# A change to a kernel

A Trainium2 kernel in Tile. Each change is traced through the code before it is run; then its result is given, and at the end why.

## The inputs

From the reference program:

~~~python
D_MODEL = 1024
BATCH = 1
SEQ = 512
DEPTH = 1
D_MIX = D_MODEL
HEAD_DIM = 64
ATTN_HEADS = (D_MIX // 2) // HEAD_DIM
ATTN_DIM = ATTN_HEADS * HEAD_DIM
CONV_DIM = D_MIX - ATTN_DIM
CONV_K = 3
IDX_HEADS = 8
IDX_DIM = 64
IDX_SCALE = (IDX_DIM ** -0.5) * (IDX_HEADS ** -0.5)
TOPK_KEYS_MAX = 256
QUERY_BLOCK = 128
ROPE_THETA = 500000.0
ROPE_DIM = HEAD_DIM // 4
N_EXPERTS = 64
TOP_K_EXPERTS = 8
EXPERT_DIM = 256
SHARED_DIM = 256
ROUTED_SCALE = 2.5
DISPATCH_BLOCK = 128
EPS = 1e-6
IN_SPLITS = (CONV_DIM, CONV_DIM, CONV_DIM, ATTN_DIM, ATTN_DIM, ATTN_DIM,
             IDX_HEADS * IDX_DIM, IDX_DIM, IDX_HEADS)
IN_COLS = sum(IN_SPLITS)
DEPTH_2 = 2
CHUNK = 64
Q_BLOCK = 128
N_MIXERS = 2
N_A = (DEPTH_2 + 1) // 2
N_B = DEPTH_2 // 2
MLA_HEADS = 8
MLA_NOPE = 128
MLA_ROPE = 64
MLA_V = 128
MLA_Q_RANK = 384
MLA_KV_RANK = 256
MLA_IN = MLA_Q_RANK + MLA_KV_RANK + MLA_ROPE
ROPE_THETA_2 = 10000.0
DIFF_HEADS = 8
DIFF_HEAD_DIM = 64
DIFF_V = 2 * DIFF_HEAD_DIM
def setup_inputs(seed=0):
    out = dict(first_inputs(seed))
    for name, value in second_inputs(seed + 1).items():
        if name != "x":
            out[name + "_2"] = value
    return out
def setup_inputs(seed=0):
    import zlib
    import numpy as np
    out = dict(_drawn_inputs(seed))
    spreads = {}
    factors = {'q_norm_g': 8.0,
     'k_norm_g': 8.0,
     'kidx_norm_g': 5.12,
     'mla_g_q_2': 8.0,
     'mla_g_kv_2': 8.0,
     'diff_lam_k1_2': 2.908,
     'diff_lam_q2_2': 56.472,
     'diff_lam_k2_2': 200.0,
     'diff_g_sub_2': 70.75}
    for name, (base, spread) in spreads.items():
        noise = np.random.default_rng([zlib.crc32(name.encode()), seed]).standard_normal(out[name].shape)
        drawn = base * np.exp(spread * noise) if base else spread * noise
        out[name] = __import__('jax').numpy.asarray(drawn.astype(out[name].dtype))
    for name, factor in factors.items():
        out[name] = (out[name] * factor).astype(out[name].dtype)
    return out
~~~

## The kernel

This version passes the check below. Parts that the changes do not touch are left out, as marked.

~~~python
import math
from contextlib import ExitStack, contextmanager
import numpy as np
import concourse.bass as bass
import concourse.tile as tile
from concourse import mybir
from concourse.bass import IndirectOffsetOnAxis
from concourse._compat import with_exitstack
F32 = mybir.dt.float32
F32R = mybir.dt.float32r
BF16 = mybir.dt.bfloat16
I32 = mybir.dt.int32
AF = mybir.ActivationFunctionType
OP = mybir.AluOpType
AX = mybir.AxisListType
PSUM = bass.MemoryType.PSUM
DRAM = bass.MemoryType.DRAM
S = 512
D = 1024
NT = 4
HEADS = 8
NE = 64
CAP = 128
DFF = 2816
ALPHA = 4.0 ** 0.25
LAMBDA_INIT = 0.8 - 0.6 * math.exp(-0.3)
# ... lines 27 to 32 stand in the diff
NR=3; RQ=3; RV=2
NF=7
BU=1
ADA='aaaaaaaa'
# ... lines 37 to 60 left out
class _Stream:
    def __init__(self, k, jobs, raw=4, ahead=1):
        self.k, self.jobs = k, jobs
        self.raw, self.ahead = raw, ahead
# ... lines 65 to 98 left out
    def _split(self):
        i = self.ns
        kind = self.jobs[i][1]
        if kind:
            t, n, v = self.rawt.pop(i)
            H, L = self.k.slot(F32R, "wh"), self.k.slot(F32R, "wl")
# ... lines 105 to 118 left out
    def get(self, joint=False):
# ... lines 120 to 133 left out
        H, L, n, v = self.hl.pop(i)
# ... lines 135 to 156 left out
class _K:
    def __init__(self, ctx, tc, a, out):
# ... lines 159 to 162 left out
        self.work = ctx.enter_context(tc.tile_pool(name="work", bufs=4))
        self.psum = ctx.enter_context(tc.tile_pool(name="psum", bufs=8, space=PSUM))
        self.dram = ctx.enter_context(tc.tile_pool(name="dram", bufs=1, space=DRAM))
# ... lines 166 to 170 left out
    def slot(self, dt=F32, name="s", shape=None):
        t = self.heap.tile([128, 2048], dt, name=name, tag="h")
        return t
    def ps(self):
        return self.psum.tile([128, 512], F32, name="b", tag="b")
    def sm(self, shape, name, dt=F32, bufs=None):
        return self.small.tile(shape, dt, name=name, bufs=bufs)
    def t2k(self, name="t2k"):
        return self.work.tile([128, 512], F32, name=name, tag="t2k")
# ... lines 180 to 183 left out
    def split(self, H, L, x, scale=None):
        nc = self.nc
        if scale is None:
            nc.scalar.activation(H, x, AF.Copy)
            nc.vector.tensor_tensor(out=L, in0=x, in1=H.bitcast(F32), op=OP.subtract)
        else:
            nc.scalar.activation(H, x, AF.Copy, scale=scale)
            nc.vector.scalar_tensor_tensor(L, x, scale, H.bitcast(F32), op0=OP.mult, op1=OP.subtract)
    def mm3(self, ps, s, m, start, stop):
        mm = self.nc.tensor.matmul
        mm(ps, s[0], m[1], start=start, stop=False)
        mm(ps, s[1], m[0], start=False, stop=False)
        mm(ps, s[0], m[0], start=False, stop=stop)
# ... lines 197 to 199 left out
        V = self.nc.vector
# ... lines 201 to 222 left out
    def bcast_row(self, ap, n, name, pool=None, eng=None):
        t = (pool or self.const).tile([128, n], F32, name=name)
        src = bass.AP(tensor=ap.tensor, offset=ap.offset, ap=[[0, 128], [1, n]])
        (eng or self.nc.scalar).dma_start(out=t, in_=src)
        return t
    def trs(self, H, L, srcs, scale=None):
        n = len(srcs)
        ps = self.ps()
# ... lines 231 to 242 left out
    def proj(self, hT, nk, tiles, n=512, hook=None, w=None):
        ps = [self.ps() for _ in range(NT)]
# ... lines 245 to 256 left out
    def by_tile(self, part, done, early=()):
# ... lines 258 to 260 left out
        for tt in range(NT):
            pss = part(tt)
# ... lines 263 to 294 left out
        w, ps = self.head.pop(0)
        self.cols(xT, w, ps, slice(256, 512))
        return ps
    def chunks(self, name, n):
        t = {}
        def f(kc, cnt=1):
# ... lines 301 to 303 left out
            H, L = t[j]
# ... lines 305 to 310 left out
        for tt in range(NT):
# ... lines 312 to 318 left out
    def tok_tiles(self, name):
        t = [self.slot(F32, name) for _ in range(2)]
        return lambda tt: t[tt // 2][:, (tt % 2) * 1024:(tt % 2) * 1024 + 1024]
# ... lines 322 to 332 left out
    def plan_attn(self):
        head = self.plan_win(3072)
        j = self.plan_ada([2, 0]) + head[:1] + self.plan_ada([3, 1])
        first = head[1:] + self.plan_win(3584, 72) + self.plan_win(2048) + self.plan_win(1536)
        first += self.plan_win(2560)
        rest = self.plan_ada([8, 9, 6, 7, 4, 5, 10, 11])
# ... lines 339 to 346 left out
        V = self.nc.vector
# ... lines 348 to 351 left out
        V.tensor_tensor(out=A, in0=t[:, :, 0:16], in1=bc(cc), op=OP.mult)
        V.tensor_tensor(out=B[:, :, 0:8], in0=t[:, :, 8:16], in1=bc(ss[:, 0:8]), op=OP.mult)
        V.tensor_tensor(out=B[:, :, 8:16], in0=t[:, :, 0:8], in1=bc(ss[:, 8:16]), op=OP.mult)
        V.tensor_tensor(out=t[:, :, 0:16], in0=A, in1=B, op=OP.add)
    def rope_tables(self):
        nc, V = self.nc, self.nc.vector
# ... lines 358 to 364 left out
        V.tensor_tensor(out=ang, in0=pf[:, :, None].to_broadcast([128, NT, 8]),
                        in1=inv[:, None, :].to_broadcast([128, NT, 8]), op=OP.mult)
# ... lines 367 to 370 left out
        r, rest = ang, 2 * math.pi
# ... lines 372 to 385 left out
        V.tensor_tensor(out=ra, in0=ra, in1=r, op=OP.max)
# ... lines 387 to 396 left out
    def heads_T(self, dst, ps, g=None, scale=None):
        nc, V = self.nc, self.nc.vector
# ... lines 399 to 406 left out
        def put(tt, t):
            H, L = dst(0, 4)
            q = slice(tt * 128, tt * 128 + 128)
            self.trs(H[:, :, q], L[:, :, q], [t[:, c * 128:c * 128 + 128] for c in range(4)], scale)
        for tt in range(NT):
# ... lines 412 to 428 left out
    def attn_block(self):
        nc, V, a, st = self.nc, self.nc.vector, self.a, self.st
# ... lines 431 to 434 left out
        st.raw, st.ahead = 2, 1
        st.pump(0)
        X = self.tok_tiles("x")
        xin = a["x"][0].rearrange("(t p) d -> p t d", p=128)
        for tt in range(NT):
# ... lines 440 to 449 left out
        st.raw = 6
# ... lines 451 to 453 left out
        for tt in range(NT):
# ... lines 455 to 477 left out
        def turn(n):
            for tt in range(NT):
                H, L = hT(4 * n, 4)
# ... lines 481 to 515 left out
        self.A2, self.gate2 = rows[1][:, :1024], rows[1][:, 1024:]
        todo = [8, 9, 6, 7, 4, 5, 10, 11]
        wait = []
        def ada_sum():
            n, t = wait.pop(0)
# ... lines 521 to 542 left out
        def ada_work():
            for i, n in enumerate(todo):
# ... lines 545 to 574 left out
                wait.append((n, t))
# ... lines 576 to 623 left out
        work = lambda qt: wk[:, (qt - 1) * 512:(qt - 1) * 512 + (qt + 1) * 128]
# ... lines 625 to 671 left out
        st.raw = RQ
        self.todo.insert(0, self.heads_T(qT, self.proj(hT, 8, (0, 4), hook=ada_feed), gain["q_norm_g"], gcol["q_norm_g"]))
        st.raw = RV
        vt = self.chunks("v", 4)
        ps = self.proj(hT, 8, (0, 4), hook=ada_feed)
        for tt in range(NT):
# ... lines 678 to 713 left out
        st.raw, st.ahead = 2, 1
# ... lines 715 to 724 left out
        def value(h, pT):
# ... lines 726 to 731 left out
            H, L = mixa(h // 2)
# ... lines 733 to 749 left out
        st.raw, st.ahead = 3, 1
# ... lines 751 to 807 left out
        for _ in fill or ():
            pass
    def soft_exp(self, ps, nk, name, bufs):
        nc, V = self.nc, self.nc.vector
        nm = self.sm([128, 1], "nm", bufs=4)
        V.tensor_reduce(nm, ps[:, :nk], AX.X, OP.max, negate=True)
        p = self.sm([128, 512], name, bufs=bufs)
        sm = self.sm([128, 1], "sum", bufs=6)
        nc.scalar.activation(p[:, :nk], ps[:, :nk], AF.Exp, bias=nm, accum_out=sm)
        return p, sm
    def attend(self, heads, logits, value, fill=None, n=0, bufs=3, ready=None):
        V = self.nc.vector
# ... lines 820 to 822 left out
        def B(h, qt):
            pr[h, qt] = self.soft_exp(lg.pop((h, qt)), (qt + 1) * 128, "p", bufs)
# ... lines 825 to 830 left out
        def E(h, qt):
            if qt == 0:
                pT[h] = [self.slot(F32R, x).rearrange("p (a b) -> p a b", b=512) for x in ("pth", "ptl")]
            self.place(pT[h], qt, pr.pop((h, qt))[0])
        def F(h, qt):
            if qt == NT - 1:
                value(h, pT.pop(h))
        self.pipeline([(h, qt) for h in heads for qt in range(NT)], [(A, 0), (B, 1), (C, 2), (F, 4), (E, 3)], fill, n, ready)
    def to_T1(self, X, hT, tt):
        for j in range(2):
            H, L = hT(4 * j, 4)
            q = slice(tt * 128, tt * 128 + 128)
            self.trs(H[:, :, q], L[:, :, q],
                     [X(tt)[:, (4 * j + i) * 128:(4 * j + i) * 128 + 128] for i in range(4)])
    def moe_units(self):
        cap = lambda r: next(c for e, c in CAPS if r < e)
        u = [((r,), (128,)) for r in range(FIX)]
# ... lines 848 to 857 stand in the diff
            for m in range(len(ranks)):
                ops.append(("up", u, m))
                if q:
                    ops.append(q.pop(0))
            q += [("down", u, m) for m in range(len(ranks))]
        return ops + q
    def plan_moe(self):
# ... lines 865 to 871 left out
        def weight(nms, k, r, ks):
            def f():
                if r < FIX:
                    v = [a[nm][0, r].rearrange("(p k) n -> p k n", k=k)[:, ks] for nm in nms]
                else:
                    if r not in regs:
                        regs[r] = self.nc.sync.value_load(self.perm[0:1, r:r + 1], min_val=0, max_val=NE - 1)
                    v = [a[nm][0, bass.ds(regs[r], 1)].rearrange("e (p k) n -> p (e k) n", k=k)[:, ks] for nm in nms]
                return v if len(v) > 1 else v[0]
            return f() if r < FIX else f
        ops = self.moe_ops()
        for i, (op, u, m) in enumerate(ops):
            r = units[u][0][m]
            if op == "up":
                j += [(weight(("w1", "w3"), 8, r, slice(4 * h, 4 * h + 4)), True) for h in range(2)]
                if i == 1:
                    j.append((kp(a["ws2"][0], 2), True))
            else:
                j.append((weight(("w2",), 2, r, slice(0, 2)), None))
        return j
    def moe_begin(self, hT):
        q = slice(0, 256)
        def f():
            self.st.raw, self.st.ahead = 4, 1
# ... lines 896 to 904 left out
    def moe_consts(self):
        nc, V, a, P = self.nc, self.nc.vector, self.a, self.outer
        tmp = self.t2k()
        io = tmp[:, 0:256].bitcast(I32)
        nc.gpsimd.iota(io, pattern=[[1, 256]], base=0, channel_multiplier=0)
        self.iota_b = P.tile([128, 256], BF16, name="iota_b")
# ... lines 911 to 915 left out
        self.before = P.tile([128, 128], BF16, name="before")
        V.tensor_scalar(self.before, self.iota_b[:, :128], self.pid, None, OP.is_gt)
        self.ident_b = P.tile([128, 128], BF16, name="ident_b")
# ... lines 919 to 935 left out
        self.idc = P.tile([128, NT, 3], BF16, name="idc")
        V.tensor_copy(self.idc[:, :, 0], self.pid.to_broadcast([128, NT]))
        for tt in range(NT):
            V.memset(self.idc[:, tt, 1:2], float(tt * 128))
        V.memset(self.idc[:, :, 2:3], 1.0)
        self.acc = self.dram.tile([S + CAP, D], F32, name="acc")
    def moe_pads(self):
        nc, V = self.nc, self.nc.vector
# ... lines 944 to 948 left out
        w, n, ps = self.head[i]
# ... lines 950 to 952 left out
    def moe_block(self, hT, h2d, x1d):
        nc, V, a, st = self.nc, self.nc.vector, self.a, self.st
        st.raw, st.ahead = MOE_RAW, 0
        late = slice(256, 512)
        self.moe_cols(hT, 0, late)
        units = self.moe_units()
        blocks = [(ranks, b, rows) for ranks, nb in units for b, rows in enumerate(nb)]
        NB = len(blocks)
        iota_b, pid, before, ident_b, ones = self.iota_b, self.pid, self.before, self.ident_b, self.ones
        rb, tie, evb, slot_row, idc = self.rb, self.tie, self.evb, self.slot_row, self.idc
        ms = self.slot(F32, "ms")
        dummy = self.sm([128, 1], "dummy", bufs=1)
        nc.scalar.activation(dummy, pid, AF.Sigmoid)
        rt = self.t2k()[:NE]
        nc.scalar.activation(rt, self.head[0][2][:NE], AF.Copy)
        st.pump(st.ns)
        st.more()
        acc = self.acc
        Mb = self.const.tile([128, NT, NE], BF16, name="Mb")
        Mp = self.const.tile([128, NT, NE], BF16, name="Mp")
        pos = self.const.tile([128, NT, NE], F32, name="pos")
        pos_b = self.const.tile([128, NT, NE], BF16, name="pos_b")
# ... lines 975 to 978 left out
        self.perm = self.const.tile([1, NE], I32, name="perm")
        ig = self.const.tile([128, NB], I32, name="ig")
        isc = self.const.tile([128, NB], I32, name="isc")
        isc2 = self.const.tile([64, NB], I32, name="isc2")
        gt = self.const.tile([128, NB], F32, name="gt")
        def pack(v, g, tmp):
            rest = g
            for i in range(3):
                V.tensor_copy(v[:, :, :, i], rest)
                if i < 2:
                    r2 = tmp[i]
                    V.tensor_tensor(out=r2, in0=rest, in1=v[:, :, :, i], op=OP.subtract)
                    rest = r2
        def tables(c, ig, is_):
            n = c.shape[1]
            tk = self.sm([128, 8], "tk")[:, :n]
            nv = self.sm([128, 8], "nv")[:, :n]
            V.tensor_tensor(out=tk, in0=c[:, :, 0], in1=c[:, :, 1], op=OP.add)
            V.tensor_scalar(nv, c[:, :, 2], -1.0, 1.0, OP.mult, OP.add)
            V.scalar_tensor_tensor(ig, nv, 4096.0, tk, op0=OP.mult, op1=OP.add)
            V.scalar_tensor_tensor(is_, nv, slot_row, tk, op0=OP.mult, op1=OP.add)
        def gates(c, gt):
# ... lines 1001 to 1012 stand in the diff
                                in0=iota_b[:, None, b * 128:b * 128 + w].to_broadcast([128, NT, w]),
                                in1=pos_b[:, :, r + m:r + m + 1].to_broadcast([128, NT, w]), op=OP.is_equal)
        def cut(i):
            return max(c for c in cuts if c <= i), min(c for c in cuts if c > i)
        def table_step(i):
# ... lines 1018 to 1022 left out
            for tt in range(NT):
                nc.tensor.matmul(pend[0][:, (i - lo) * 3:(i - lo) * 3 + 3], masks[i][:, tt], idc[:, tt],
# ... lines 1025 to 1027 left out
            if i + 1 == hi:
# ... lines 1029 to 1031 left out
                tables(c[:, :n], ig[:, lo:hi], isc[:, lo:hi])
                V.tensor_copy(isc2[:, lo:hi], isc[64:, lo:hi])
                if lo:
                    gate_end(i, pend[0])
# ... lines 1036 to 1041 stand in the diff
            for tt in range(NT):
                nc.tensor.matmul(ps[:, o:o + 3 * n], P[:, tt], vals[:, tt, r:r + n].rearrange("p n c -> p (n c)"),
                                 start=tt == 0, stop=tt == NT - 1)
        def gate_end(i, ps):
            lo, hi = cut(i)
            n = hi - lo
            c = self.sm([128, 8, 3], "tg")
            src = ps[:, 32:80].rearrange("p (n c) -> p n c", c=6)
            V.tensor_copy(c[:64, :n], src[:64, :n, 0:3])
            x = lo
            while x < hi:
                y = x
                while y < hi and len(blocks[y][0]) == len(blocks[x][0]):
                    y += 1
                s = 3 * (len(blocks[x][0]) - 1)
                V.tensor_copy(c[64:, x - lo:y - lo], src[64:, x - lo:y - lo, s:s + 3])
                x = y
            gates(c[:, :n], gt[:, lo:hi])
        nt = [0]
        def table_upto(n):
            while nt[0] < min(n, NB):
                table_step(nt[0])
                nt[0] += 1
        def gather(x, idx):
            nc.gpsimd.indirect_dma_start(out=x, out_offset=None, in_=h2d,
                                         in_offset=IndirectOffsetOnAxis(ap=idx, axis=0),
                                         bounds_check=S - 1, oob_is_err=False)
        def scatter(o, idx):
            nc.gpsimd.indirect_dma_start(out=acc, out_offset=IndirectOffsetOnAxis(ap=idx, axis=0),
                                         in_=o, in_offset=None, compute_op=OP.add)
        xg = self.tok_tiles("xg")
        ng = [0]
        def gather_upto(n):
            while ng[0] < min(n, NB):
                i = ng[0]
                table_upto(min(c for c in cuts if c > i))
                ranks, _, rows = blocks[i]
                rows += 64 * (len(ranks) - 1)
                gather(xg(i % 4)[:rows], ig[:rows, i:i + 1])
                ng[0] += 1
        te = lambda x: x.rearrange("p (t e) -> p t e", e=NE)
        def route():
# ... lines 1084 to 1087 left out
            sc, bz, wk, _ = [te(ms[:, i * 256:i * 256 + 256]) for i in range(4)]
# ... lines 1089 to 1167 left out
        def shared():
# ... lines 1169 to 1175 left out
            def act(f, pg, pu):
                sg = self.t2k()
                nc.scalar.activation(sg, pg, AF.Silu)
                V.tensor_tensor(out=sg, in0=sg, in1=pu, op=OP.mult)
                self.split(*sT(f), sg)
# ... lines 1181 to 1189 left out
        def shared_down():
# ... lines 1191 to 1193 left out
            for tt in range(NT):
                q = slice(tt * 128, tt * 128 + 128)
                o = sh[:, (tt % 2) * 1024:(tt % 2) * 1024 + 1024]
                for n in range(2):
                    ps = self.ps()
                    c = slice(n * 512, n * 512 + 512)
                    for f in range(2):
                        H, L = sT(f)
# ... lines 1202 to 1208 left out
        work = shared()
        for j, n in enumerate(route()):
# ... lines 1211 to 1213 left out
            for _ in range(n):
                next(work, None)
        for _ in work:
            pass
        def xpose(x):
            t = self.slot(F32R, "xet")
            xv = x.rearrange("p (d k) -> p k d", k=8)
            for j in range(2):
                self.trs(t[:, j * 512:j * 512 + 512].rearrange("p (a b) -> p a b", b=128),
                         t[:, 1024 + j * 512:1536 + j * 512].rearrange("p (a b) -> p a b", b=128),
                         [xv[:, 4 * j + i] for i in range(4)])
            r = lambda t: t.rearrange("p (a b) -> p a b", b=128)
            return r(t[:, :1024]), r(t[:, 1024:])
        def up(ps, xT, w, half):
            o = ps.rearrange("p (m n) -> p m n", m=2)
            for kk in range(4):
                kc = 4 * half + kk
                self.mm3(o, (xT[0][:, kc], xT[1][:, kc]), (w[0][:, :, kk], w[1][:, :, kk]), kc == 0, kc == 7)
        def act(sg, ps, rows):
            nc.scalar.activation(sg[rows, :256], ps[rows, :256], AF.Silu)
            V.tensor_tensor(out=sg[rows, 256:], in0=sg[rows, :256], in1=ps[rows, 256:], op=OP.mult)
        def act_t(sg):
            av = sg[:, 256:].rearrange("p (f k) -> p k f", k=2)
            t = self.small.tile([128, 256], F32, name="aet", bufs=4)
            ps = self.ps()
            for f in range(2):
                self.tr(ps[:, f * 128:f * 128 + 128], av[:, f])
            nc.scalar.activation(t, ps[:, :256], AF.Copy)
            return t
        def down(aT, w, gate, o, rows):
            for n in range(2):
                ps = self.ps()
                c = slice(n * 512, n * 512 + 512)
                for f in range(2):
                    nc.tensor.matmul(ps, aT[:, f * 128:f * 128 + 128], w[:, f, c], start=f == 0, stop=f == 1)
                if n:
# ... lines 1250 to 1255 stand in the diff
        st.raw, st.ahead = LR, LA
        ops = self.moe_ops()
        xT, sgs, aTs, outs, ready = {}, {}, {}, {}, []
        half = []
        def transpose_in(u):
            if u < len(units):
                for b in range(first[u], first[u + 1]):
                    xT[b] = xpose(xg(b % 4))
        def acts(u, m, pss):
            ranks, nb = units[u]
            rows = slice(64 * m, 64 * m + 64) if len(ranks) > 1 else slice(0, 128)
            if m == 0:
                sgs[u] = [self.t2k("sg") for _ in nb]
            for sg, ps in zip(sgs[u], pss):
                act(sg, ps, rows)
            if m + 1 == len(ranks):
                ready.append(u)
        def acts_t():
            for u in ready:
                aTs[u] = [act_t(sg) for sg in sgs.pop(u)]
            ready.clear()
        def overflow():
            W = 96
# ... lines 1279 to 1286 left out
            for (e, c0), (_, c1) in zip(CAPS, CAPS[1:]):
# ... lines 1288 to 1292 left out
            cn = self.sm([NE, 4], "cn", bufs=1)
            V.tensor_copy(cn, psq[:NE, 0:4])
            fl = self.sm([NE, NB4], "fl", bufs=1)
# ... lines 1296 to 1301 stand in the diff
            tot = self.sm([128, NB4 + 1], "tot", bufs=1)
            V.memset(tot, 0.0)
            for b in range(NB4):
                V.tensor_tensor(out=tot[:, b + 1:b + 2], in0=tot[:, b:b + 1], in1=psf[:, NB4 + b:NB4 + b + 1], op=OP.add)
            pl = self.sm([NE, NB4], "pl", bufs=1)
# ... lines 1307 to 1313 stand in the diff
            V.tensor_copy(col[:, 0], cn[:, 2:3].to_broadcast([NE, 128]))
            V.tensor_copy(col[:, 1], pid[:NE].to_broadcast([NE, 128]))
# ... lines 1316 to 1321 stand in the diff
                                     start=b == 0, stop=b == NB4 - 1)
            ll = self.const.tile([128, 3, W + 1], F32, name="ll")
            V.memset(ll, 0.0)
            V.tensor_copy(ll[:, :, 0:W], lst[:, 0:3 * W].rearrange("p (a b) -> p a b", b=W))
            li = self.const.tile([128, 1], I32, name="li")
            nov = self.const.tile([128, 1], I32, name="nov")
# ... lines 1328 to 1342 stand in the diff
                for tt in range(NT):
                    nc.scalar.dma_start(out=X(tt), in_=x1d[tt * 128:tt * 128 + 128])
                self.mla_consts()
            if op == "up":
                bs = range(first[u], first[u + 1])
                table_upto(min(nt[0] + 2, ng[0] + 10))
                for i in range(nt[0], min(nt[0] + 2, ng[0] + 12, NB)):
# ... lines 1350 to 1352 left out
                pss = [self.ps() for _ in bs]
                for b, ps in zip(bs, pss):
                    up(ps, xT[b], w, 0)
                acts_t()
                w = st.get(True)
                for b, ps in zip(bs, pss):
                    up(ps, xT[b], w, 1)
                if m + 1 == len(ranks):
                    transpose_in(u + 1)
                    gather_upto(first[min(u + 2, len(units))] + 3)
                acts(u, m, pss)
            else:
                if u in ready:
# ... lines 1366 to 1371 stand in the diff
                        if not half:
                            t = self.slot(F32, "eo")
                            half.extend([t[:, 1024:], t[:, :1024]])
                        outs[u].append(half.pop())
                for b, n in enumerate(nb):
# ... lines 1377 to 1458 stand in the diff
        self.row(t[:, D:], b, l * D, D)
        return t[:, :D], t[:, D:]
    def ln_half(self, X, lst, tt, n):
        if n == 0:
            lst[tt] = self.sm([128, 2, 6], "ln_st", bufs=4)
        self.nc.vector.bn_stats(lst[tt][:, n], X(tt)[:, n * 512:n * 512 + 512])
    def ln(self, y, st, g, b):
        V = self.nc.vector
# ... lines 1467 to 1469 left out
        V.scalar_tensor_tensor(y, y, mv[:, 0:1], g, op0=OP.subtract, op1=OP.mult)
        V.scalar_tensor_tensor(y, y, r, b, op0=OP.mult, op1=OP.add)
    def ln_done(self, X, rows, add, out):
        hT, save = out
        lst = {}
        def half(tt, ps, n):
            add(tt, ps, n)
            self.ln_half(X, lst, tt, n)
        def f(tt, *pss):
            for i, ps in enumerate(pss):
                half(tt, ps, 2 - len(pss) + i)
            self.ln(X(tt), lst[tt], *rows)
# ... lines 1482 to 1488 left out
    def reload(self, d):
        Y = self.tok_tiles("y")
        for tt in range(NT):
# ... lines 1492 to 1494 left out
        V = self.nc.vector
# ... lines 1496 to 1499 left out
    def out_proj(self, mix, X, rows, out, early):
        V = self.nc.vector
# ... lines 1502 to 1504 left out
        _, done = self.ln_done(X, rows, add, out)
        ws = [self.st.get() for _ in range(2)]
        self.by_tile(lambda tt: [self.part(mix, self.ps(), tt, [(4, w)]) for w in ws], done, [early] if early else ())
    def rope_f(self, t, tab):
        V = self.nc.vector
        G = t.shape[1]
        A = self.t2k()[:, :G * 64].rearrange("p (g d) -> p g d", d=64)
        bc = lambda x: x[:, None, :].to_broadcast([128, G, x.shape[1]])
        V.tensor_tensor(out=A[:, :, 0:32], in0=t[:, :, 32:64], in1=bc(tab[:, 64:96]), op=OP.mult)
        V.tensor_tensor(out=A[:, :, 32:64], in0=t[:, :, 0:32], in1=bc(tab[:, 96:128]), op=OP.mult)
        V.tensor_tensor(out=t, in0=t, in1=bc(tab[:, 0:64]), op=OP.mult)
        V.tensor_tensor(out=t, in0=t, in1=A, op=OP.add)
    def plan_mla(self):
# ... lines 1518 to 1522 left out
        j.append((uq[:, :, :, 128:192], True))
        for i in range(4):
            hs = slice(2 * i, 2 * i + 2)
            j.append(([uq[:, :, hs, 0:128], uk[:, :, hs, :]], True))
        return j + self.plan_sq(a["mla_w_o_2"][0])
    def mla_consts(self):
        nc, a = self.nc, self.a
        gq = self.slot(F32, "gq")
        self.row(gq[:, 0:384], a["mla_g_q_2"], 0, 384)
        self.row(gq[:, 384:640], a["mla_g_kv_2"], 0, 256)
        tab = gq[:, 640:1152].rearrange("p (t n) -> p t n", n=128)
        nc.scalar.dma_start(out=tab, in_=a["rope_m"])
        cm = gq[:, 1152:1280]
        nc.scalar.dma_start(out=cm, in_=a["cmask"])
# ... lines 1537 to 1543 stand in the diff
        ck = self.slot(F32R, "ck").rearrange("p (a b) -> p a b", b=512)
        def cT(kc, cnt=1):
            if kc < 4:
                return cT4(kc, cnt)
# ... lines 1548 to 1552 left out
        def compress(tt, ps, ps2):
            sv = self.sm([128, 4], "mla_sv")
            for i, src in enumerate((ps[:, 0:384], ps[:, 384:512], ps2[:, 0:128])):
                j = self.t2k()
                nc.scalar.activation(j[:, :src.shape[1]], src, AF.Square, accum_out=sv[:, i:i + 1])
# ... lines 1558 to 1560 left out
            t, t2 = self.t2k(), self.t2k()
# ... lines 1562 to 1569 left out
            for c0, src, n in ((0, t, 4), (4, t2, 2)):
                H, L = cT(c0, n)
                self.trs(H[:, :, q], L[:, :, q], [src[:, i * 128:i * 128 + 128] for i in range(n)])
# ... lines 1573 to 1575 left out
        st.ahead = 1
        for tt in range(NT):
# ... lines 1578 to 1582 left out
                self.mm3(ps, (xH[:, q], xL[:, q]), (wH[:, kc % 4], wL[:, kc % 4]), kc == 0, kc == 7)
            for kc in range(8):
                xH, xL = xT(kc)
                self.mm3(ps2[:, :192], (xH[:, q], xL[:, q]), (wc[0][:, kc], wc[1][:, kc]), kc == 0, kc == 7)
# ... lines 1587 to 1592 stand in the diff
            self.todo.append(compress(tt, ps, ps2))
            self.tick()
        self.drain()
        krH, krL = cT(5)
        cur = {}
        def project(hp):
            qd, kd, vd = [self.slot(F32R, n) for n in ("qd", "kd", "vd")]
            wq, wk = st.get()
            for j in range(2):
# ... lines 1602 to 1604 left out
                self.split(qd[:, j * 512:j * 512 + 512], qd[:, 1024 + j * 512:1536 + j * 512], p, scale)
# ... lines 1606 to 1609 left out
                self.split(kd[:, j * 512:j * 512 + 512], kd[:, 1024 + j * 512:1536 + j * 512], p)
                yield
            for tt in range(NT):
# ... lines 1613 to 1618 left out
                self.split(vd[:, tt * 256:tt * 256 + 256], vd[:, 1024 + tt * 256:1280 + tt * 256], p[:, :256])
# ... lines 1620 to 1623 left out
        def rotate(tt, ps):
            t = self.t2k()
            nc.scalar.activation(t, ps, AF.Copy)
# ... lines 1627 to 1629 left out
            H, L = qrT(0, 4)
# ... lines 1631 to 1633 left out
        for tt in range(NT):
# ... lines 1635 to 1642 left out
        for _ in project(0):
# ... lines 1644 to 1646 left out
        def logits(h, qt):
            qd, kd, _ = cur[h // 2]
# ... lines 1649 to 1667 left out
        X = []
# ... lines 1669 to 1674 left out
        st.raw, st.ahead = 1, 1
        self.attend(range(HEADS), logits, value, fill(), 0.8, ready=lambda h, qt: h // 2 in cur)
        st.raw, st.ahead = 3, 1
        X, = X
# ... lines 1679 to 1693 left out
    def ffn_block(self, l, X, xT, out, early):
        nc, V, a, st = self.nc, self.nc.vector, self.a, self.st
        st.raw, st.ahead = 4, 1
        st.more()
        rows = self.ln_rows(a["ln_ffn_g_2"], a["ln_ffn_b_2"], l)
        for half, (f0, f1) in enumerate(((0, 6), (6, 11))):
            nf = 2 * (f1 - f0)
            aT = self.chunks("at", nf)
# ... lines 1702 to 1707 left out
            for f in range(f1 - f0):
                gs = []
                for i in range(2):
                    if half == f == 0:
                        pss = self.begun(xT)
                    else:
                        w, pss = st.get(), []
                    for j in range(2):
# ... lines 1716 to 1721 left out
                        if i == 0:
                            sg = self.t2k()
# ... lines 1724 to 1736 left out
            else:
                first, done = self.ln_done(X, rows, add, out)
# ... lines 1739 to 1751 left out
    def diff_block(self, xT, xd, out, early):
        nc, V, a, st = self.nc, self.nc.vector, self.a, self.st
        st.raw, st.ahead = 3, 1
# ... lines 1755 to 1775 left out
        V.tensor_tensor(out=nl, in0=lam[:, 1:2], in1=lam[:, 0:1], op=OP.subtract)
# ... lines 1777 to 1779 left out
        def project(hp):
            qd, kd, vd = [self.slot(F32R, n) for n in ("qd", "kd", "vd")]
            for t, sc in ((qd, 0.125), (kd, None)):
                pss = self.begun(xT) if hp == 0 else None
# ... lines 1784 to 1806 left out
        lg, pr, pT, acc = {}, {}, {}, {}
        def A(h, qt):
            qd, kd, _ = cur[h // 2]
# ... lines 1810 to 1831 left out
        def E(h, qt):
            p0 = pr.pop((h, qt))[0][0]
            nk = (qt + 1) * 128
            t = self.sm([128, 2, 512], "pt", F32R)
            H, L = t[:, 0, :nk], t[:, 1, :nk]
            if qt:
                H, L = [x.rearrange("p (a b) -> p a b", b=128) for x in (H, L)]
            self.trs(H, L, [p0[:, kb * 128:kb * 128 + 128] for kb in range(qt + 1)])
            pT[h, qt] = t
# ... lines 1841 to 1863 left out
        def I(h, qt):
            if qt == NT - 1:
                t = acc.pop(h)
                H, L = mixo(h)
                self.trs(H.rearrange("p (a b) -> p a b", b=128), L.rearrange("p (a b) -> p a b", b=128),
                         [t[:, i * 128:i * 128 + 128] for i in range(NT)])
        for _ in project(0):
            pass
        X = []
# ... lines 1873 to 1877 left out
        st.raw, st.ahead = 2, 1
# ... lines 1879 to 1881 left out
        st.raw, st.ahead = 3, 1
        X, = X
# ... lines 1884 to 1892 left out
def kernel_body(ctx: ExitStack, tc: tile.TileContext, a, out):
    ctx.enter_context(tc.manual_schedule())
    k = _K(ctx, tc, a, out)
    k.st = _Stream(k, k.plan_attn() + k.plan_moe() + k.plan_mla() + k.plan_ffn(0) + k.plan_diff() + k.plan_ffn(1))
    with tc.tile_pool(name="outer", bufs=1) as k.outer:
        with k.phase():
            h2T, h2d, x1d = k.attn_block()
        with k.phase():
            X, acc = k.moe_block(h2T, h2d, x1d)
    T = [k.chunks("xt", 8) for _ in range(4)]
    d = [k.dram.tile([S, D], F32, name=f"xd{i}") for i in range(2)]
    with k.phase():
        X = k.mla_block(k.moe_sum(X, acc, T[0], d[0]), T[0], d[0], (T[1], None),
# ... lines 1906 to 1908 left out
    with k.phase():
        X = k.diff_block(T[2], d[1], (T[3], None), k.begin(T[3]))
# ... lines 1911 to 1927 left out
~~~

## The check

Each version is built for the chip and then run in the instruction-level simulator with its race detector on. The run must end, and the outputs must be finite and agree with the reference within bounds. A version can fail by a data race, a semaphore race, a deadlock, NaN or inf, wrong values, a read of memory that it has not written, or a refusal by the build. The simulator fills memory that was never written with NaN and refuses most reads of bytes that still belong to an earlier tile. Tile gives a tile its slot at its first write; tiles of one tag take their slots in the order in which the code first writes them, while other ready work may be reordered; a deadlock over slots is found when the kernel is built. The race detector takes semaphore waits and drains, with what follows from them, as order. Queue order serves between TensorE's matmuls and transposes, except in the row-tile case below; on another engine it does not order a compute instruction's write after an earlier compute instruction's read, whatever the distance. It also counts as data races, when nothing orders them, two engines on one PSUM bank and 32-partition quadrant, reads included; two matmuls from different row tiles of one tiling mode into one bank and quadrant; and two Pool instructions in which different Q7 cores both read or both write the same 16 partitions, the cores being counted from each operand's start partition. A wait on an engine's compute instruction covers its earlier compute instructions. Most reads of SBUF or PSUM bytes last written under another tensor's name are refused, padding included.

## Change 1, to the kernel above

~~~diff
--- before.py
+++ after.py
@@ -27,6 +27,8 @@
 NEG = -1e30
 SLOTS = 22
 FIX, PAIRS = 2, 16
+OVER = 40
+LATE = 3
 CAPS = ((2, 128), (5, 192), (16, 128), (24, 96), (32, 80), (50, 64), (64, 48))
 LR=9; LA=2; MOE_RAW=7
 MORE=(5,6)
@@ -848,10 +850,10 @@
         two = [((r,), (128, cap(r) - 128)) for r in range(FIX, NE) if cap(r) > 128]
         one = [((r,), (cap(r),)) for r in range(FIX, NE - 2 * PAIRS) if cap(r) <= 128]
         pairs = [((r, r + 1), (cap(r),)) for r in range(NE - 2 * PAIRS, NE, 2)]
-        rest = one[:-2] + pairs
+        rest = one[:-LATE] + pairs
         for i, x in enumerate(two):
             rest.insert(5 + i * 12, x)
-        return u + rest + one[-2:]
+        return u + rest + one[-LATE:]
     def moe_ops(self):
         ops, q = [], []
         for u, (ranks, _) in enumerate(self.moe_units()):
@@ -1001,12 +1003,19 @@
             V.tensor_tensor(out=gt, in0=c[:, :, 2], in1=c[:, :, 1], op=OP.add)
             V.tensor_tensor(out=gt, in0=gt, in1=c[:, :, 0], op=OP.add)
         cuts = [0, 2, 4] + list(range(8, NB, 8)) + [NB]
+        self.tailP, self.tail = [], []
         pend = {}
         masks = {}
         def table_mask(i):
             ranks, b, _ = blocks[i]
             r, n = ranks[0], len(ranks)
             P = masks[i] = self.small.tile([128, NT, 128], BF16, name="P", bufs=2)
+            if i >= NB - LATE:
+                V.memset(P, 0.0)
+                w = blocks[i][2]
+                V.tensor_tensor(out=P[:, :, :w], in0=iota_b[:, None, :w].to_broadcast([128, NT, w]),
+                                in1=pos_b[:, :, r:r + 1].to_broadcast([128, NT, w]), op=OP.is_equal)
+                return
             for m in range(n):
                 w = 128 // n
                 V.tensor_tensor(out=P[:, :, m * w:m * w + w],
@@ -1036,6 +1045,15 @@
         def gate_step(i, ps):
             lo, _ = cut(i)
             P = masks.pop(i)
+            if i >= NB - LATE:
+                if not self.tailP:
+                    self.tailP.append(self.slot(F32R, "ptail"))
+                pt = self.ps()
+                for tt in range(NT):
+                    q = slice(tt * 128, tt * 128 + 128)
+                    nc.tensor.matmul(pt[:, q], P[:, tt], ident_b, start=True, stop=True)
+                k = (i - NB + LATE) * 512
+                nc.scalar.activation(self.tailP[0][:, k:k + 512], pt, AF.Copy)
             ranks = blocks[i][0]
             r, n = ranks[0], len(ranks)
             o = 32 + (i - lo) * 6
@@ -1250,6 +1268,13 @@
                     nc.scalar.activation(o[rows, c], ps[rows], AF.Copy, scale=gate[rows])
                 else:
                     V.tensor_scalar(o[rows, c], ps[rows], gate[rows], None, OP.mult)
+        def down_tail(aT, w, gate, t):
+            for n in range(2):
+                ps = self.ps()
+                c = slice(n * 512, n * 512 + 512)
+                for f in range(2):
+                    nc.tensor.matmul(ps, aT[:, f * 128:f * 128 + 128], w[:, f, c], start=f == 0, stop=f == 1)
+                self.split(t[:, c], t[:, 1024 + n * 512:1536 + n * 512], ps, gate)
         first = [0]
         for _, nb in units:
             first.append(first[-1] + len(nb))
@@ -1296,6 +1321,7 @@
             flb = self.sm([NE, NB4], "flb", BF16, bufs=1)
             V.tensor_tensor(out=fl, in0=cn[:, 0:1].to_broadcast([NE, NB4]), in1=base, op=OP.is_gt)
             V.tensor_copy(flb, fl)
+            yield
             psf = self.ps()
             nc.tensor.matmul(psf[:NE, 0:NB4], before[:NE, :NE], flb, start=True, stop=True)
             nc.tensor.matmul(psf[:, NB4:2 * NB4], ones[:NE, :], flb, start=True, stop=True)
@@ -1307,7 +1333,6 @@
             V.tensor_tensor(out=pl, in0=tot[:NE, 0:NB4], in1=psf[:NE, 0:NB4], op=OP.add)
             V.scalar_tensor_tensor(pl, fl, -4096.0, pl, op0=OP.mult, op1=OP.add)
             V.tensor_scalar(pl, pl, 4096.0, None, OP.add)
-            lst = self.ps()
             tmp = self.slot(F32, "ms")[:NE].bitcast(BF16)
             oh = tmp[:, 0:NB4 * W].rearrange("p (a b) -> p a b", b=W)
             col = tmp[:, 1024:1024 + (NB4 + 2) * 128].rearrange("p (a b) -> p a b", b=128)
@@ -1316,6 +1341,8 @@
             for b in range(NB4):
                 V.tensor_scalar(oh[:, b], iota_b[:NE, :W], pl[:, b:b + 1], None, OP.is_equal)
                 V.tensor_copy(col[:, 2 + b], base[:, b:b + 1].to_broadcast([NE, 128]))
+            yield
+            lst = self.ps()
             for i in range(3):
                 for b in range(NB4):
                     nc.tensor.matmul(lst[:, i * W:i * W + W], col[:, i if i < 2 else 2 + b], oh[:, b],
@@ -1328,15 +1355,91 @@
             V.tensor_copy(li, ll[:, 0, 0:1])
             V.tensor_copy(nov, tot[:, NB4:])
             self.over = (ll, W), li, nov
+            yield
+        def overflow_loop():
+            over, li, nov = self.over
+            ovt = self.slot(F32, "ov_t")
+            ll, W = over
+            nreg = nc.values_load(nov[0:1, 0:1], min_val=0, max_val=W)
+            with self.tc.For_i(0, nreg) as _:
+                ereg = nc.sync.value_load(li[0:1, 0:1], min_val=0, max_val=NE - 1)
+                wt = []
+                src = {nm: a[nm][0, bass.ds(ereg, 1)].rearrange("e (p k) n -> p (e k) n", k=k)
+                       for nm, k in (("w1", 8), ("w3", 8), ("w2", 2))}
+                for i in range(2):
+                    wv = self.slot(F32, f"ov_{i}")
+                    v = wv.rearrange("p (m k n) -> p m k n", m=2, n=256)
+                    for m, nm in enumerate(("w1", "w3")):
+                        nc.sync.dma_start(out=v[:, m], in_=src[nm][:, 4 * i:4 * i + 4])
+                    wt.append(wv)
+                wv = self.slot(F32, "ov_w2")
+                nc.sync.dma_start(out=wv.rearrange("p (k n) -> p k n", k=2), in_=src["w2"])
+                wt.append(wv)
+                oe = self.sm([128, NE], "ov_oe", bufs=1)
+                V.tensor_scalar(oe, iota_b[:, :NE], ll[:, 1, 0:1], None, OP.is_equal)
+                oeb = oe[:, None, :].to_broadcast([128, NT, NE])
+                px = self.sm([128, NT], "ov_px", bufs=1)
+                gx = self.sm([128, NT, 1], "ov_gx", bufs=1)
+                tmp = te(ovt[:, :256])
+                V.tensor_tensor(out=tmp, in0=pos, in1=oeb, op=OP.mult)
+                V.tensor_reduce(px, tmp, AX.X, OP.add)
+                V.tensor_scalar(px, px, ll[:, 2, 0:1], None, OP.subtract)
+                tmp = te(ovt[:, 256:512])
+                V.tensor_tensor(out=tmp, in0=g, in1=oeb, op=OP.mult)
+                V.tensor_reduce(gx[:, :, 0], tmp, AX.X, OP.add)
+                vx = self.sm([128, NT, 1, 3], "ov_v", BF16, bufs=1)
+                pack(vx, gx, [self.sm([128, NT, 1], "gres", bufs=2) for _ in range(2)])
+                ps = self.ps()
+                P = self.sm([128, NT, 128], "ov_P", BF16, bufs=1)
+                for tt in range(NT):
+                    V.tensor_scalar(P[:, tt], iota_b[:, :128], px[:, tt:tt + 1], None, OP.is_equal)
+                for o, v in ((0, idc), (3, vx[:, :, 0])):
+                    for tt in range(NT):
+                        nc.tensor.matmul(ps[:, o:o + 3], P[:, tt], v[:, tt], start=tt == 0, stop=tt == NT - 1)
+                ig1 = self.sm([128, 1], "ov_ig", I32, bufs=1)
+                is1 = self.sm([128, 1], "ov_is", I32, bufs=1)
+                gt1 = self.sm([128, 1], "ov_gt", bufs=1)
+                c, cg = self.sm([128, 8, 3], "tc")[:, :1], self.sm([128, 8, 3], "tg")[:, :1]
+                V.tensor_copy(c[:, 0], ps[:, 0:3])
+                V.tensor_copy(cg[:, 0], ps[:, 3:6])
+                tables(c, ig1, is1)
+                gates(cg, gt1)
+                xo = self.slot(F32, "ov_x")
+                V.memset(xo[:, :1024], 0.0)
+                gather(xo[:, :1024], ig1)
+                xTe = xpose(xo[:, :1024])
+                H, L = self.slot(F32R, "wh"), self.slot(F32R, "wl")
+                four = lambda t: t.rearrange("p (m k n) -> p m k n", m=2, n=256)
+                ps = self.ps()
+                for i in range(2):
+                    self.split(H, L, wt[i])
+                    up(ps, xTe, (four(H), four(L)), i)
+                sg = ovt[:, 512:1024]
+                act(sg, ps, slice(0, 128))
+                aT = act_t(sg)
+                o = xo[:, 1024:]
+                down(aT, wt[2].rearrange("p (k n) -> p k n", k=2), gt1, o, slice(0, 128))
+                scatter(o, is1)
+                l2 = ovt[:, 1024:1027 + 3 * W].rearrange("p (a b) -> p a b", b=W + 1)
+                V.tensor_copy(l2, ll)
+                V.tensor_copy(ll[:, :, 0:W], l2[:, :, 1:W + 1])
+                V.tensor_copy(li, ll[:, 0, 0:1])
         transpose_in(0)
         for i, (op, u, m) in enumerate(ops):
             ranks, nb = units[u]
             if i == 2:
                 for _ in shared_down():
                     table_upto(min(nt[0] + 1, 9))
-            if i == 40:
-                overflow()
-            if i > len(ops) - 4:
+            if i == OVER:
+                late = overflow()
+            if i >= OVER:
+                next(late, None)
+            if i == OVER + 4:
+                st.raw = 2
+            if i == OVER + 8:
+                overflow_loop()
+                st.raw = LR
+            if i > len(ops) - 5:
                 st.raw = 3
             if i == len(ops) - 8:
                 X = self.tok_tiles("x1")
@@ -1366,6 +1469,13 @@
                     acts_t()
                 w = st.get()
                 rows = slice(64 * m, 64 * m + 64) if len(ranks) > 1 else slice(0, 128)
+                if first[u] >= NB - LATE:
+                    t = self.slot(F32R, "otail")
+                    self.tail.append(t)
+                    down_tail(aTs[u][0], w, gt[:, first[u]:first[u] + 1], t)
+                    if len(self.tail) == LATE - 1:
+                        self.sum_tile(0)
+                    continue
                 if m == 0:
                     outs[u] = []
                     for _ in nb:
@@ -1377,82 +1487,43 @@
                     i = first[u] + b
                     down(aTs[u][b], w, gt[:, i:i + 1], outs[u][b], rows)
                     scatter(outs[u][b][rows][:n], (isc2 if m else isc)[:n, i:i + 1])
-        over, li, nov = self.over
-        ll, W = over
-        nreg = nc.values_load(nov[0:1, 0:1], min_val=0, max_val=W)
-        with self.tc.For_i(0, nreg) as _:
-            ereg = nc.sync.value_load(li[0:1, 0:1], min_val=0, max_val=NE - 1)
-            wt = []
-            src = {nm: a[nm][0, bass.ds(ereg, 1)].rearrange("e (p k) n -> p (e k) n", k=k)
-                   for nm, k in (("w1", 8), ("w3", 8), ("w2", 2))}
-            for i in range(2):
-                wv = self.slot(F32, f"ov_{i}")
-                v = wv.rearrange("p (m k n) -> p m k n", m=2, n=256)
-                for m, nm in enumerate(("w1", "w3")):
-                    nc.sync.dma_start(out=v[:, m], in_=src[nm][:, 4 * i:4 * i + 4])
-                wt.append(wv)
-            wv = self.slot(F32, "ov_w2")
-            nc.sync.dma_start(out=wv.rearrange("p (k n) -> p k n", k=2), in_=src["w2"])
-            wt.append(wv)
-            oe = self.sm([128, NE], "ov_oe", bufs=1)
-            V.tensor_scalar(oe, iota_b[:, :NE], ll[:, 1, 0:1], None, OP.is_equal)
-            oeb = oe[:, None, :].to_broadcast([128, NT, NE])
-            px = self.sm([128, NT], "ov_px", bufs=1)
-            gx = self.sm([128, NT, 1], "ov_gx", bufs=1)
-            tmp = te(self.t2k()[:, :256])
-            V.tensor_tensor(out=tmp, in0=pos, in1=oeb, op=OP.mult)
-            V.tensor_reduce(px, tmp, AX.X, OP.add)
-            V.tensor_scalar(px, px, ll[:, 2, 0:1], None, OP.subtract)
-            tmp = te(self.t2k()[:, :256])
-            V.tensor_tensor(out=tmp, in0=g, in1=oeb, op=OP.mult)
-            V.tensor_reduce(gx[:, :, 0], tmp, AX.X, OP.add)
-            vx = self.sm([128, NT, 1, 3], "ov_v", BF16, bufs=1)
-            pack(vx, gx, [self.sm([128, NT, 1], "gres", bufs=2) for _ in range(2)])
-            ps = self.ps()
-            P = self.small.tile([128, NT, 128], BF16, name="P", bufs=2)
-            for tt in range(NT):
-                V.tensor_scalar(P[:, tt], iota_b[:, :128], px[:, tt:tt + 1], None, OP.is_equal)
-            for o, v in ((0, idc), (3, vx[:, :, 0])):
-                for tt in range(NT):
-                    nc.tensor.matmul(ps[:, o:o + 3], P[:, tt], v[:, tt], start=tt == 0, stop=tt == NT - 1)
-            ig1 = self.sm([128, 1], "ov_ig", I32, bufs=1)
-            is1 = self.sm([128, 1], "ov_is", I32, bufs=1)
-            gt1 = self.sm([128, 1], "ov_gt", bufs=1)
-            c, cg = self.sm([128, 8, 3], "tc")[:, :1], self.sm([128, 8, 3], "tg")[:, :1]
-            V.tensor_copy(c[:, 0], ps[:, 0:3])
-            V.tensor_copy(cg[:, 0], ps[:, 3:6])
-            tables(c, ig1, is1)
-            gates(cg, gt1)
-            gather(xg(0), ig1)
-            xTe = xpose(xg(0))
-            H, L = self.slot(F32R, "wh"), self.slot(F32R, "wl")
-            four = lambda t: t.rearrange("p (m k n) -> p m k n", m=2, n=256)
-            ps = self.ps()
-            for i in range(2):
-                self.split(H, L, wt[i])
-                up(ps, xTe, (four(H), four(L)), i)
-            sg = self.t2k("sg")
-            act(sg, ps, slice(0, 128))
-            aT = act_t(sg)
-            o = wt[0][:, :1024]
-            down(aT, wt[2].rearrange("p (k n) -> p k n", k=2), gt1, o, slice(0, 128))
-            scatter(o, is1)
-            l2 = self.t2k()[:, 0:3 * W + 3].rearrange("p (a b) -> p a b", b=W + 1)
-            V.tensor_copy(l2, ll)
-            V.tensor_copy(ll[:, :, 0:W], l2[:, :, 1:W + 1])
-            V.tensor_copy(li, ll[:, 0, 0:1])
+                if first[u] + len(nb) == NB - LATE and m + 1 == len(ranks):
+                    self.X, self.E = X, self.tok_tiles("ar")
+                    for tt in range(NT):
+                        nc.sync.dma_start(out=self.E(tt), in_=acc[tt * 128:tt * 128 + 128])
         return X, acc
     def moe_sum(self, X, acc, xT, xd):
-        E = self.tok_tiles("ar")
-        for tt in range(NT):
-            self.nc.sync.dma_start(out=E(tt), in_=acc[tt * 128:tt * 128 + 128])
+        pss = {}
+        def share(tt):
+            pss[tt] = [self.ps() for _ in range(2)]
+            for n, ps in enumerate(pss[tt]):
+                k = 0
+                for b, t in enumerate(self.tail):
+                    P = self.tailP[0][:, b * 512 + tt * 128:b * 512 + tt * 128 + 128]
+                    for o in (1024, 0):
+                        self.nc.tensor.matmul(ps, P, t[:, o + n * 512:o + n * 512 + 512], start=k == 0,
+                                              stop=k == 2 * len(self.tail) - 1)
+                        k += 1
         def prep(tt):
             V = self.nc.vector
-            V.tensor_tensor(out=E(tt), in0=E(tt), in1=self.gate2, op=OP.mult)
-            V.tensor_tensor(out=X(tt), in0=X(tt), in1=E(tt), op=OP.add)
+            if tt not in pss:
+                share(tt)
+            if tt:
+                self.sum_tile(tt)
+            for n, ps in enumerate(pss.pop(tt)):
+                c = slice(n * 512, n * 512 + 512)
+                e = self.E(tt)[:, c]
+                V.tensor_tensor(out=e, in0=ps, in1=self.gate2[:, c], op=OP.mult)
+                V.tensor_tensor(out=X(tt)[:, c], in0=X(tt)[:, c], in1=e, op=OP.add)
             self.nc.scalar.dma_start(out=xd[tt * 128:tt * 128 + 128], in_=X(tt))
             self.to_T1(X, xT, tt)
+        share(0)
+        share(1)
         return prep
+    def sum_tile(self, tt):
+        V, X, E = self.nc.vector, self.X, self.E
+        V.tensor_tensor(out=E(tt), in0=E(tt), in1=self.gate2, op=OP.mult)
+        V.tensor_tensor(out=X(tt), in0=X(tt), in1=E(tt), op=OP.add)
     def ln_rows(self, g, b, l):
         t = self.slot(F32, "lnrow")
         self.row(t[:, :D], g, l * D, D)
@@ -1537,7 +1608,7 @@
         self.mla_c = gq, tab, cm
     def mla_block(self, prep, xT, xd, out, early):
         nc, V, a, st = self.nc, self.nc.vector, self.a, self.st
-        st.raw, st.ahead = 3, 0
+        st.raw, st.ahead = 1, 0
         gq, tab, cm = self.mla_c
         cmr = self.const.tile([128, 128], F32R, name="cmr")
         cT4 = self.chunks("ct", 4)
@@ -1587,6 +1658,7 @@
             if tt < NT - 2:
                 prep(tt + 2)
             if tt == 1:
+                st.raw = 3
                 st.more()
                 V.tensor_copy(cmr, cm)
             self.tick()
~~~

### Trace

1. Hunks in order:
- Constants `OVER = 40`, `LATE = 3`.
- `moe_units` keeps three single units for last.
- `table_mask` gets a tail form of `P`.
- `gate_step` adds a PSUM bank `pt` and heap slot `ptail`.
- `down_tail` writes F32R slots `otail`.
- `overflow` becomes a generator.
- `overflow_loop` moves forward to op 48, with slots `ov_t`, `ov_x` and small tile `ov_P`.
- The tail skips `scatter`; `ar` is loaded earlier.
- `moe_sum` adds matmuls of `tailP` with `tail`; `sum_tile` is new.
- `mla_block` starts with `st.raw` 1 and returns to 3 at tt 1.

2. Which blocks form the tail? `two` holds r = 2, 3, 4 with two blocks each, `one` holds r = 5..31 (27 units), `pairs` holds 16 and `FIX` gives 2. That makes 48 units and NB = 2 + 6 + 27 + 16 = 51. `cuts` ends 40, 48, 51. The tail is blocks 48, 49, 50 with r = 29, 30, 31 and cap 80: exactly the last cut, one rank and b = 0 each. `pos_b[:, :, r:r + 1]` with `iota_b[:, None, :w]` is therefore the right comparison.

3. Is every byte of `P` written? `V.memset(P, 0.0)` covers [128, 4, 128], then `P[:, :, :80]` is overwritten. Both are VectorE writes to one tile, so Tile orders them. Columns 80..127 are zero, so tokens beyond the cap are left to the overflow loop and not counted twice.

4. Transposed mask: `matmul(pt[:, q], P[:, tt], ident_b, start=True, stop=True)` gives [slot, token] in 128 columns. Four such groups share one bank. Each is complete when the next starts; `first_mm` clears bits and not data, as the Trainium skill's page on PSUM states, so the earlier columns survive. The copy goes to k = 0, 512, 1024 and ends at 1536 of 2048. The values are 0 and 1, exact in F32R.

5. Gates for rows 80..127: `gate_end` copies `src[:64]` and `src[64:]` with s = 0. Those rows come from zero columns of `P`, so `gt` is 0 there. The gather fills 80 rows; `xg` rows above hold finite values from earlier writes into the same tiles. Zero gate and zero mask row keep them out.

6. `down_tail`: the product lies in one bank. `split` writes H by `activation(H, x, AF.Copy, scale=scale)`, then VectorE reads the bank and H. VectorE needs H, so the two readers are ordered and do not collide. `scalar_tensor_tensor` has one PSUM tensor input, which is legal. t[:, 0:1024] and t[:, 1024:2048] are both filled over n = 0, 1.

7. Order of the last ops. There are 64 ups and 64 downs, 128 ops. With two downs pending after the pairs, the end is 120 up45, 121 down44.0, 122 up46, 123 down44.1, 124 up47, 125 down45, 126 down46, 127 down47. `X` is made at 120. At 123, `first[44] + 1 == 48` and m is 1, so `E` is loaded after the last scatter. Can the load miss an accumulate? All ordinary and overflow scatters name `acc` before it in the program, and Tile waits for the DMA completion. At 126 `len(self.tail) == 2` calls `sum_tile(0)` once; X and E exist by then.

8. `moe_sum`: `share(tt)` reads tailP columns b·512 + tt·128 as stationary and the L and H halves as moving. k runs 0..5, start at 0 and stop at 5. `prep` calls `sum_tile` only for tt 1..3, so tile 0 is not scaled twice. X + (acc + tail)·gate2 results. `share(0)` and `share(1)` hold four of eight banks until their preps, leaving four for transposes.

9. Overflow stages: op 40 ends at the first yield, 41 at the second, and 42 writes `self.over`; 43 ends quietly. The loop is emitted at 48, before down23. Is `psf` still read across a yield? It is written and read in the same stage. `oh` and `col` live from 41 to 42, which keeps one slot a little longer.

10. Does the moved loop overwrite live work? `xg(0)` and `P` are in use mid-phase, but the loop now has `ov_x` and `ov_P`. `V.memset(xo[:, :1024], 0.0)` precedes the bounded gather, so skipped rows are not unwritten. `xo[:, 1024:]` receives both halves of `down`. `ovt` parts: 0..256, 256..512, 512..1024, and 1024..1315, with 3·97 = 291; each is written before it is read. With zero trips nothing reads `ovt` later. `pos`, `g` and `idc` were also read at the old, later place.

11. Heap at the loop: it needs `ov_t`, `ov_0`, `ov_1`, `ov_w2`, `ov_x`, `xet`, `wh`, `wl`, eight slots. Outside: xg 2, the gate2 row 1, next `xet` 1, `eo` 1, about two split pairs 4, and raw limited to 2 since op 44 plus perhaps one. That is about 11 or 12, so 19 or 20 of 22. The stream's own lines are left out; the limit `st.raw = 2` is what makes this fit.

12. Heap at ops 120 to 127: x1 2, ar 2, ptail 1, gate2 1, gq 1, xet 1, eo 1, split pairs 4 and up to 9 raw give 22 at op 123. That touches the limit and does not pass it. The cap is 3 from op 124, and the `otail` slots follow the freeing of weights.

13. Heap in `mla_block`: x1 2, ar 2, ptail 1, otail 3, gate2 1, gq 1, xt 4, three weight pairs 6, raw 1 make 21. `ct` and `ck` would add 3. `prep(3)` at tt 1 is the last reader of x1, ar, ptail, otail and gate2, and stands before that trip's ticks. If `compress(0)` yields before its `trs`, the slots are free by then; the yield lines are left out. `st.raw = 3` comes only after `prep(3)`.

14. SBUF: `ov_P` adds 4·128·2 = 1024 bytes per partition to the small pool. The full total cannot be formed from the printed lines.

15. No printed line gives a race, an unwritten read or a wrong value. The riskiest access is the early read of `acc` into `E`, closed by its place after the last non-tail `scatter` in program order. The remaining risk is a slot deadlock at op 123, in the loop or at the first `compress`, where the counts come close to 22. The forecast is a pass.

Verdict before the run: it passes the check (chance of passing: 68 in 100).

### Result

The version passed the check. It also gave the right result on a Trainium2 chip.

## Why change 1 passed

A near version deadlocked:

~~~text
DeadlockException: Deadlock detected!
Tile t2k_6634 (needed by I-6601, BassTileLoopBlock from kernel.py::1363) is waiting for a slot of tag 't2k' (without tag= or offset=, a tile's tag is its name) of pool 'work' (bufs=4); only 1 of that tag's slots is held (by sg_6584), but this control-flow block can't start until as many are free as its body uses.
If the tiles on a line above must be live at the same time, raise bufs= for their tag or give some of them another tag.
  line 1994, in kernel: with tile.TileContext(nc) as tc:
~~~

From that version to this one:

~~~diff
--- before.py
+++ after.py
@@ -1359,4 +1359,5 @@
         def overflow_loop():
             over, li, nov = self.over
+            ovt = self.slot(F32, "ov_t")
             ll, W = over
             nreg = nc.values_load(nov[0:1, 0:1], min_val=0, max_val=W)
@@ -1380,9 +1381,9 @@
                 px = self.sm([128, NT], "ov_px", bufs=1)
                 gx = self.sm([128, NT, 1], "ov_gx", bufs=1)
-                tmp = te(self.t2k()[:, :256])
+                tmp = te(ovt[:, :256])
                 V.tensor_tensor(out=tmp, in0=pos, in1=oeb, op=OP.mult)
                 V.tensor_reduce(px, tmp, AX.X, OP.add)
                 V.tensor_scalar(px, px, ll[:, 2, 0:1], None, OP.subtract)
-                tmp = te(self.t2k()[:, :256])
+                tmp = te(ovt[:, 256:512])
                 V.tensor_tensor(out=tmp, in0=g, in1=oeb, op=OP.mult)
                 V.tensor_reduce(gx[:, :, 0], tmp, AX.X, OP.add)
@@ -1414,5 +1415,5 @@
                     self.split(H, L, wt[i])
                     up(ps, xTe, (four(H), four(L)), i)
-                sg = self.t2k("sg")
+                sg = ovt[:, 512:1024]
                 act(sg, ps, slice(0, 128))
                 aT = act_t(sg)
@@ -1420,5 +1421,5 @@
                 down(aT, wt[2].rearrange("p (k n) -> p k n", k=2), gt1, o, slice(0, 128))
                 scatter(o, is1)
-                l2 = self.t2k()[:, 0:3 * W + 3].rearrange("p (a b) -> p a b", b=W + 1)
+                l2 = ovt[:, 1024:1027 + 3 * W].rearrange("p (a b) -> p a b", b=W + 1)
                 V.tensor_copy(l2, ll)
                 V.tensor_copy(ll[:, :, 0:W], l2[:, :, 1:W + 1])
@@ -1608,5 +1609,5 @@
     def mla_block(self, prep, xT, xd, out, early):
         nc, V, a, st = self.nc, self.nc.vector, self.a, self.st
-        st.raw, st.ahead = 3, 0
+        st.raw, st.ahead = 1, 0
         gq, tab, cm = self.mla_c
         cmr = self.const.tile([128, 128], F32R, name="cmr")
@@ -1658,4 +1659,5 @@
                 prep(tt + 2)
             if tt == 1:
+                st.raw = 3
                 st.more()
                 V.tensor_copy(cmr, cm)
~~~

The easiest break was moving the overflow loop from after the last op into the op loop. By the builder's message, a control-flow block cannot start until as many slots of a tag are free as its body uses.

In the near version the body asked for four `t2k` tiles: two `tmp`, `sg = self.t2k("sg")` and `l2`. Pool `work` has `bufs=4`. The message names one slot held, by `sg_6584`.

The code gives the likely owner. The loop is emitted before op 48, which is down23. Up24 at op 47 made `sgs[24]` with one tile, and `acts_t()` reads it only at a later op. Four were needed, three were free, and the tile's reader stands behind the loop. At the old place, after all ops, no such tile was pending.

Here `ovt = self.slot(F32, "ov_t")` stands before `For_i` and takes one heap slot. The body uses its columns 0:256, 256:512, 512:1024 and 1024:1315, so it needs no `t2k` slot. `xo` and `ov_P` likewise keep it off `xg(0)` and the live masks.

The sums hold too: `E` loads `acc` after the last ordinary scatter in program order, and the tail enters once through `tailP`.

The trace in hindsight. The forecast was right. Steps 2 to 8 and 10 decided it: the tail is blocks 48 to 50, every byte read is written, and nothing is added twice. Step 10 listed the four parts of `ovt` but never said why they had left `t2k`. Step 11 counted only heap slots for the loop; the body's demand on `t2k`, now 0 of 4, and on PSUM, seven `self.ps()` calls of 8 banks, was not counted. Steps 11 to 13 rested on left-out stream, `chunks` and `compress` lines. The result settles their deadlock doubts and the small-pool space left open in step 14; it does not confirm the exact counts.

To carry over. When a dynamic loop is moved in among pipelined work, count for each pool tag the tiles its body uses; where they are at most `bufs`, as here, add the other tiles still held where the loop starts with their readers behind it, and compare the sum with `bufs`.
